# A change to a kernel

A Trainium2 kernel in raw Bass for eight cores. Each change is traced through the code before it is run; then its result is given, and at the end why.

## The inputs

From the reference program:

~~~python
D_MODEL = 2048
BATCH = 2
SEQ = 4096
DEPTH = 1
HEAD_DIM = 128
N_HEADS = D_MODEL // HEAD_DIM
N_MOBA_HEADS = N_HEADS // 2
N_FOX_HEADS = N_HEADS - N_MOBA_HEADS
W_MOBA = N_MOBA_HEADS * HEAD_DIM
W_FOX = N_FOX_HEADS * HEAD_DIM
IN_COLS = 3 * W_MOBA + 3 * W_FOX + N_FOX_HEADS
MOBA_BLOCK = 256
MOBA_TOPK = 3
MOBA_Q_CHUNK = 32
FOX_Q_BLOCK = 128
FOX_GATE_BIAS = 2.0
ROPE_THETA = 10000.0
N_MEM = 256
N_XATTN_HEADS = 4
XATTN_DIM = N_XATTN_HEADS * HEAD_DIM
D_FF = 5632
CONV_WIDTH = 3
RMS_EPS = 1e-6
NEG = -1e30
SCALE = 1.0 / math.sqrt(HEAD_DIM)
def setup_inputs(seed: int = 0) -> dict:
    key = jax.random.key(seed)
    ks = jax.random.split(key, 20)
    f32 = jnp.float32
    def nrm(k, shape, fan_in):
        return jax.random.normal(k, shape, f32) * (fan_in ** -0.5)
    def gain(k, shape):
        return 1.0 + 0.02 * jax.random.normal(k, shape, f32)
    return {
        "x": jax.random.normal(ks[0], (BATCH, SEQ, D_MODEL), f32),
        "mem": jax.random.normal(ks[1], (BATCH, N_MEM, D_MODEL), f32),
        "attn_norm_g": gain(ks[2], (DEPTH, D_MODEL)),
        "w_in": nrm(ks[3], (DEPTH, D_MODEL, IN_COLS), D_MODEL),
        "b_f": FOX_GATE_BIAS + 0.1 * jax.random.normal(ks[4], (DEPTH, N_FOX_HEADS), f32),
        "w_o": nrm(ks[5], (DEPTH, W_MOBA + W_FOX, D_MODEL), W_MOBA + W_FOX),
        "xattn_norm_g": gain(ks[6], (DEPTH, D_MODEL)),
        "mem_norm_g": gain(ks[7], (DEPTH, D_MODEL)),
        "w_cq": nrm(ks[8], (DEPTH, D_MODEL, XATTN_DIM), D_MODEL),
        "w_ckv": nrm(ks[9], (DEPTH, D_MODEL, 2 * XATTN_DIM), D_MODEL),
        "w_co": nrm(ks[10], (DEPTH, XATTN_DIM, D_MODEL), XATTN_DIM),
        "ffn_norm_g": gain(ks[11], (DEPTH, D_MODEL)),
        "w_up": nrm(ks[12], (DEPTH, D_MODEL, 2 * D_FF), D_MODEL),
        "conv_w": nrm(ks[13], (DEPTH, CONV_WIDTH, 2 * D_FF), CONV_WIDTH),
        "conv_b": 0.02 * jax.random.normal(ks[14], (DEPTH, 2 * D_FF), f32),
        "w_down": nrm(ks[15], (DEPTH, D_FF, D_MODEL), D_FF),
        "final_norm_g": gain(ks[16], (D_MODEL,)),
    }
~~~

## The kernel

This version passes the check below. Parts that the changes do not touch are left out, as marked.

~~~python
import numpy as np
import ml_dtypes
import concourse.bass as bass
import concourse.mybir as mybir
from concourse.bass_utils import run_bass_kernel_spmd
F32 = mybir.dt.float32
BF16 = mybir.dt.bfloat16
AF = mybir.ActivationFunctionType
ALU = mybir.AluOpType
AX = mybir.AxisListType
NPBF = ml_dtypes.bfloat16
D = 2048
KC = 16
NH = 16
SQ = 258
NQ = 4 * SQ
NX = 4 * 1026
SCALE = 1.0 / float(np.sqrt(128.0))
NEGM = -30000.0
DFF = 5632
NFC = 44
CW = 344
ORDER = [0, 8, 1, 2, 3] + list(range(9, 16)) + [4, 5, 6, 7]
MOBA = [h < 8 for h in ORDER]
MI = [sum(MOBA[:p]) for p in range(NH)]
FI = [p - MI[p] for p in range(NH)]
MAC = []
for _s in range(4):
    MAC += [(_s, 4 * _s)] + [(_s, b) for b in range(4 * _s + 4) if b != 4 * _s]
ENDS = [3, 11, 23, 39]
NM = 40
def _nfix(i):
    s, b = MAC[i]
    return int(b == 4 * s or b == 4 * s + 3 or b == 4 * s - 1)
FIXES = [sum(_nfix(k) for k in range(i)) for i in range(NM + 1)]
ROPE = [('K', 0), ('Q', 0), ('K', 1), ('K', 2), ('Q', 1), ('K', 3), ('K', 4), ('Q', 2), ('K', 5), ('K', 6), ('Q', 3), ('K', 7)]
SEQ = "K0 V0 Q0 K1 V1 K2 V2 Q1 K3 V3 K4 V4 Q2 K5 K6 V5 Q3 K7 V6 G0 V7 T0 T1".split()
MEM_A = 6
NT = 32
PRO = {NT + 3: ['T0', 'T1']}
for _g in range(8):
    PRO[4 * _g + 4] = ['K%d' % _g] + (['v%d' % (_g - 1)] if 1 <= _g < 7 else [])
    PRO[4 * _g + 5] = ['V%d' % _g] + (['G0'] if _g == 7 else [])
    PRO[4 * _g + 6] = ['z%d' % _g] + (['Q%d' % (_g // 2)] if _g % 2 == 0 else [])
    if _g < 6:
        PRO[4 * _g + 7] = ['k%d' % _g]
NPRO = NT + 4
ROPE_PRO = {r: next(n for n in PRO if kind + str(i) in PRO[n]) for r, (kind, i) in enumerate(ROPE)}
UNITS = [(int(u[0] in 'kv'), u[0].upper(), int(u[1])) for _n in sorted(PRO) for u in PRO[_n] if u[0] != 'z']
NU0 = len(UNITS)
STEPS = {1: {3: [('Q', 0, 2, None)], 5: [('Q', 1, 2, None)], 8: [('K', 6, 0, None)], 9: [('K', 6, 1, None)], 12: [('Q', 2, 2, None)],
             15: [('K', 7, 0, None)], 16: [('K', 7, 1, None)], 19: [('Q', 3, 2, None)],
             22: [('V', 6, 0, None)], 23: [('V', 6, 1, None)], 26: [('V', 7, 0, None)], 27: [('V', 7, 1, None)]}}
UNITS += [(1, kind, idx) for k in sorted(STEPS[1]) for kind, idx, half, pr in STEPS[1][k] if half]
for _p in range(2, NH):
    seq = [u for u in SEQ if MOBA[_p] or u[0] not in 'GT']
    if _p == MEM_A:
        seq = seq[:seq.index('V3')] + ['S0'] + seq[seq.index('V3'):]
    if MEM_A < _p <= MEM_A + 4:
        seq = seq + ['M%d' % (2 * (_p - MEM_A - 1)), 'M%d' % (2 * (_p - MEM_A - 1) + 1)]
    UNITS += [(_p, u[0], int(u[1])) for u in seq]
    step, at = 1, {}
    pend = None
    for u in seq:
        kind, idx = u[0], int(u[1])
        rope = MOBA[_p] and kind in 'KQ'
        if kind in 'KV':
            at.setdefault(step, []).append((kind, idx, 0, pend))
            at.setdefault(step + 1, []).append((kind, idx, 1, None))
            step += 2
            pend = ROPE.index((kind, idx)) if rope else None
        elif kind == 'Q':
            at.setdefault(step, []).append((kind, idx, 2, pend))
            step += 1
            pend = ROPE.index((kind, idx)) if rope else None
        elif kind == 'M':
            at.setdefault(38 + idx % 2, []).append((kind, idx, 2, None))
        else:
            at.setdefault(step if kind == 'T' else step - 1, []).append((kind, idx, 2, None))
    STEPS[_p] = at
UNO = {u: i for i, u in enumerate(UNITS)}
BANK, PREV = [], []
_last = {}
for _i, _u in enumerate(UNITS):
    b = (0, 1, 4, 5)[_i % 4] if _i < NU0 else (_i - NU0) % 2
    BANK.append(b)
    PREV.append(_last.get(b))
    _last[b] = _i
UDONE = lambda p, kind, idx: UNO[(p, kind, idx)] + 1
LASTU = [max(i for i, u in enumerate(UNITS) if u[0] == p) + 1 for p in range(NH)]
VS = [u for u in UNITS if u[1] == 'V']
VN = {u: i + 1 for i, u in enumerate(VS)}
KQ1 = [u[1:] for u in UNITS if u[0] == 1 and u[1] in 'KQ']
KQN = lambda p, kind, idx: 12 * FI[p] + (KQ1.index((kind, idx)) if p == 1 else ROPE.index((kind, idx))) + 1
XB = ['MABCNABC'[n % 8] for n in range(24)] + list('MBNCMSNM')
XPREV = [max([m for m in range(n) if XB[m] == XB[n]], default=None) for n in range(NT)]
XUSE = [XB[:n + 1].count(XB[n]) for n in range(NT)]
STG = [('w', 0, 0), ('w', 0, 2), ('p', 1, 0), ('p', 1, 2), ('w', 0, 1), ('x', 29, 0), ('w', 1, 1), ('w', 1, 0), ('w', 1, 2)]
for _p in range(NH - 2):
    if _p == MEM_A - 1:
        STG += [('s', 0, 0), ('s', 1, 0), ('n', 0, 0), ('n', 1, 0)]
    if MEM_A <= _p < MEM_A + 4:
        STG += [('m', 2 * (_p - MEM_A), 0), ('m', 2 * (_p - MEM_A) + 1, 0)]
    STG += [('w', _p + 2, 1), ('w', _p + 2, 0), ('w', _p + 2, 2)]
STGNO = {u: i for i, u in enumerate(STG)}
CASTNO = {u: sum(v[0] in 'wmp' for v in STG[:i]) + 1 for u, i in STGNO.items()}
NCAST = sum(v[0] in 'wmp' for v in STG)
def wfirst(p, kind, idx):
    if p == 1:
        return {('K', 0): ('p', 1, 0), ('V', 0): ('p', 1, 2), ('Q', 0): ('w', 1, 1), ('K', 6): ('w', 1, 0), ('V', 6): ('w', 1, 2)}.get((kind, idx))
    return ('w', p, 'KQV'.index(kind)) if idx == 0 else None
WS = [('o', c, 0) for c in range(16)] + [('q', h, 0) for h in range(4)] + [('c', k, 0) for k in range(4)]
WS += [('u', c, g) for c in range(NFC) for g in range(2)] + [('d', c, q) for c in range(16) for q in range(4)]
WSNO = {u: i for i, u in enumerate(WS)}
def _ws_eng(u):
    if u[0] == 'o':
        return 'pool' if u[1] < 3 else 'act'
    if u[0] == 'q':
        return 'act'
    if u[0] == 'c':
        return 'pool'
    if u[0] == 'u':
        return 'pool' if u[2] == 0 or u[1] < 2 else 'act'
    return 'pool' if u[2] % 2 == 0 else 'act'
WSENG = [_ws_eng(u) for u in WS]
WSVAL = [WSENG[:i + 1].count(WSENG[i]) for i in range(len(WS))]
YPOOL = [0, 1, 2, 3, 4]
YDVE = list(range(5, 16))
YORD = [5, 6, 0, 7, 8, 1, 9, 10, 2, 11, 12, 3, 13, 14, 4, 15]
RING2 = [('q', 0, h) for h in range(4)]
for _cg in range(3):
    for _h in range(4):
        if _cg < 2:
            RING2.append(('q', _cg + 1, _h))
        if _cg >= 1:
            RING2 += [('c', _cg - 1, 4 * _h + k) for k in range(4)]
RING2 += [('c', 2, c) for c in range(16)]
R2NO = {u: i for i, u in enumerate(RING2)}
def build_program():
    nc = bass.Bass("TRN2", target_bir_lowering=False, dynamic_dma_scratch_size=512)
    pe, act, dve, pool, sp = nc.tensor, nc.scalar, nc.vector, nc.gpsimd, nc.sync
    def din(name, shape, dt=F32):
        return nc.dram_tensor(name, list(shape), dt, kind="ExternalInput").ap()
    xo_d = din("xo", [4, 128, KC * 130]); xr_d = din("xr", [28, 128, KC * 128]); xh_d = din("xh", [4, 128, 4 * NQ])
    mem_d = din("memT", [2, 128, 8 * 256])
    gains_d = din("gains", [128, 5 * 16])
    wh_d = din("wh", [NH, 3, 128, KC * 128]); wz_d = din("wz", [128, KC * 8])
    wo_d = din("wo", [16, 128, KC * 128]); wcq_d = din("wcq", [4, 128, KC * 128]); wckv_d = din("wckv", [8, 128, KC * 128])
    wco_d = din("wco", [4, 128, D]); wup_d = din("wup", [NFC, 2, 128, KC * 128]); wdn_d = din("wdn", [16, 4, 128, 11 * 128])
    csk_d = din("csk", [8, 128, 1024]); csq_d = din("csq", [4, 128, 2 * SQ])
    convw_d = din("convw", [128, 88 * 3]); convb_d = din("convb", [128, 88]); bf_d = din("bfr", [128, 8])
    kbias_d = din("kbias", [128, 32]); halov_d = din("halov", [128, 1]); order_d = din("order4", [128, 128]); trif_d = din("trif", [128, 128])
    pastb_d = din("pastbias", [128, 144]); past01_d = din("past01", [128, 144], BF16); own01_d = din("own01", [128, 144], BF16)
    identb_d = din("identb", [128, 128], BF16); rperm_d = din("rperm", [128, 128], BF16); onesb_d = din("onesb", [128, 128], BF16)
    onesf_d = din("onesf", [128, 128]); triext_d = din("triext", [128, 130], BF16); hm_d = din("hm", [128, 4], BF16)
    esel_d = din("esel", [128, 16 * 128], BF16)
    y_d = nc.dram_tensor("y", [16, 128, 1024], F32, kind="ExternalOutput").ap()
    mixT_d = nc.dram_tensor("mixT_d", [NH, 128, NQ], BF16, kind="Internal").ap()
    hres_d = nc.dram_tensor("hres_d", [16, 128, NQ], F32, kind="Internal").ap()
# ... lines 160 to 168 left out
    s_yout = sem("y_out")
    s_wc, s_wpool, s_wact = sem("head_weights"), sem("w_by_pool"), sem("w_by_act")
    s_eps, s_sq, s_sum, s_ln, s_rs, s_xn, s_mem0 = (sem(n) for n in ("eps", "sq", "sumsq", "ln", "rstd", "xn", "masks_clear"))
    s_z, s_zb, s_ze, s_sp, s_cum, s_Tb, s_E, s_Es, s_C = (sem(n) for n in ("z", "zb", "zexp", "softplus", "cum_psum", "totals", "E_psum", "E", "C"))
# ... lines 173 to 186 left out
    def place(name, shape, dt, off=None):
        n = int(np.prod(shape[1:])) * (4 if dt == F32 else 2)
        if off is None:
            off = top[0]
            top[0] = (off + n + 31) // 32 * 32
        return nc.alloc_sbuf_tensor_at("sb_" + name, list(shape), dt, offset=off), off
    def new(name, shape, dt):
        return place(name, shape, dt)[0]
    def over(name, shape, dt, off):
        return place(name, shape, dt, off)[0]
# ... lines 197 to 239 left out
    kT, V, qT, maskT = [kT0, kT1], [V0_, V1_], [q0, q1], [m0, m1]
# ... lines 241 to 248 left out
    XCOL = {'A': 1540, 'B': 1668, 'C': 1796}
# ... lines 250 to 283 left out
    a3 = [aXg + 4096 * c for c in range(8)] + [aK1 + 4096 * c for c in range(4)] + [aQ, aQ + 4128, aCs, aCs + 4128]
    h3 = [over("h3_%d" % c, [128, 1024], F32, a3[c]) for c in range(16)]
    sq3 = [over("sq3_%d" % i, [128, 1024], F32, aX + 4096 * i) for i in range(2)]
    acc3 = over("acc3", [128, 1024], F32, aMisc)
    rstd3 = over("rstd3", [128, 1024], F32, aK2)
    pst = nc.alloc_psum_tensor("ps", [128, 8 * 512], F32)
    ps = pst[:].rearrange("p (b n) -> p b n", b=8)
    psb = pst[:].bitcast(BF16).rearrange("p (b n) -> p b n", b=8)
    gain = lambda k, c: gains[:, k, c:c + 1]
    G_ATTN, G_MEM, G_X, G_FFN, G_FIN = range(5)
    xcol = lambda n: (1026 * (n // 8) + (0 if n % 8 == 0 else 2 + 128 * (n % 8)), 130 if n % 8 == 0 else 128)
    kcol = lambda g: 1026 * (g // 2) + 2 + 512 * (g % 2)
    vcol = lambda kt: 1026 * (kt // 8) + 2 + 128 * (kt % 8)
    RN = lambda p, r: 12 * MI[p] + r
    def xtile(n, q):
        b, w = XB[n], xcol(n)[1]
        if b == 'N':
            return xtN[q][:]
        t = {'M': xtM, 'S': xtS}.get(b)
        return t[:, 8 * q:8 * q + 8, 0:w] if t is not None else xv[:, 8 * q:8 * q + 8, XCOL[b]:XCOL[b] + 128]
    def xt_in(e, n):
        if XB[n] == 'S':
            e.wait_ge(s_stg, 16 * (STGNO[('x', 29, 0)] + 1))
        else:
            e.wait_ge(s_xt['MABCN'.index(XB[n])], (32 if XB[n] == 'N' else 16) * XUSE[n])
    rope_n = lambda r: 512 if ROPE[r][0] == 'K' else SQ
    def bank_free(e, i):
        if PREV[i] is None:
            return
        p, kind, idx = UNITS[PREV[i]]
        if kind in 'KQ':
            if MOBA[p]:
                e.wait_ge(s_rot, RN(p, ROPE.index((kind, idx))) + 1)
            else:
                e.wait_ge(s_kq, KQN(p, kind, idx))
        elif kind == 'V':
            e.wait_ge(s_V, VN[(p, 'V', idx)])
        elif kind == 'G':
            e.wait_ge(s_gm, MI[p] + 1)
        elif kind == 'T':
            e.wait_ge(s_mT, 3 * MI[p] + (1 if idx == 0 else 3))
        elif kind == 'S':
            e.wait_ge(s_mln, 1)
        else:
            e.wait_ge(s_kv2, idx + 1)
    def ws_cast(e, u):
        w = WSNO[u]
        e.wait_ge(s_wpool if WSENG[w] == 'pool' else s_wact, WSVAL[w])
    def sp_x(n):
        b = XB[n]
        if XPREV[n] is not None:
            sp.wait_ge(s_xn, XPREV[n] + 1)
        if n % 8 == 0:
            sp.dma_start(out=xtM[:], in_=xo_d[n // 8].rearrange("p (k c) -> p k c", k=KC)).then_inc(s_xt[0], 16)
            return
        src = xr_d[7 * (n // 8) + n % 8 - 1].rearrange("p (k c) -> p k c", k=KC)
        if b == 'S':
            sp.wait_ge(s_wc, CASTNO[('w', 0, 1)])
            sp.dma_start(out=xtS[:], in_=src).then_inc(s_stg, 16)
        elif b == 'N':
            for q in range(2):
                sp.dma_start(out=xtN[q][:], in_=src[:, 8 * q:8 * q + 8, :]).then_inc(s_xt[4], 16)
        else:
            dst = xtM[:, :, 0:128] if b == 'M' else xv[:, :, XCOL[b]:XCOL[b] + 128]
            sp.dma_start(out=dst, in_=src).then_inc(s_xt['MABC'.index(b)], 16)
    def sp_stage(u):
        i = STGNO[u]
        if i:
            pk, pi, pj = STG[i - 1]
            if pk in 'wmp':
                sp.wait_ge(s_wc, CASTNO[STG[i - 1]])
            elif pk == 'x':
                sp.wait_ge(s_xn, pi + 1)
            elif pk == 's':
                sp.wait_ge(s_msq, pi + 1)
            else:
                sp.wait_ge(s_memn, pi + 1)
        kind, a, b = u
        src = wh_d[a, b] if kind in 'wp' else (wckv_d[a] if kind == 'm' else mem_d[a])
        sp.dma_start(out=stage[:], in_=src).then_inc(s_stg, 16)
    def sp_cs(p, r):
        R = RN(p, r)
        if R >= 2:
            sp.wait_ge(s_rope, R - 1)
        if p == 12 and r < 2:
            sp.wait_ge(s_unit, UDONE(MEM_A + 4, 'M', 7))
        kind, i = ROPE[r]
        if kind == 'K':
            sp.dma_start(out=cs[R % 2][:], in_=csk_d[i]).then_inc(s_cs[R % 2], 16)
        else:
            sp.dma_start(out=cs[R % 2][:, 0:2 * SQ], in_=csq_d[i]).then_inc(s_cs[R % 2], 16)
    def sp_mix(e):
        p, s = e // 4, e % 4
        sp.wait_ge(s_mix, e + 1)
        sp.dma_start(out=mixT_d[p, :, SQ * s:SQ * (s + 1)], in_=mixo[e % 2][:]).then_inc(s_mixout[e % 2], 16)
    def sp_ws(u):
        w = WSNO[u]
        kind, a, b = u
        if w >= 3:
            ws_cast(sp, WS[w - 3])
        elif w < 2:
            sp.wait_ge(s_pv, NM * 15)
        else:
            sp.wait_ge(s_wc, NCAST)
        n = 11 * 128 if kind == 'd' else 2048
        src = {'o': wo_d, 'q': wcq_d, 'c': wco_d}[kind][a] if kind in 'oqc' else (wup_d[a, b] if kind == 'u' else wdn_d[a, b])
        sp.dma_start(out=ws[w % 3][:, 0:n], in_=src).then_inc(s_ws[w % 3], 16)
    def sp_before():
        sp_x(0)
        for t_, d_ in [(identb, identb_d), (rperm, rperm_d), (onesb, onesb_d), (triext, triext_d), (hm, hm_d), (halov, halov_d), (onesf, onesf_d),
                       (gains, gains_d.rearrange("p (a b) -> p a b", a=5)), (trif, trif_d), (order4, order_d), (bfr, bf_d),
                       (wzf, wz_d.rearrange("p (a b) -> p a b", a=KC)), (kbias, kbias_d.rearrange("p (a b) -> p a b", a=4))]:
            sp.dma_start(out=t_[:], in_=d_).then_inc(s_const, 16)
        sp_x(1)
        sp_stage(('w', 0, 0))
        for n in range(2, NPRO):
            if n < NT:
                sp_x(n)
            if n == 3:
                sp_cs(0, 0)
                sp_cs(0, 1)
            if n in (4, 6, 7, 8):
                sp_stage(STG[(4, 6, 7, 8).index(n) + 1])
            if n == 12:
                sp.wait_ge(s_eps, 2)
                for t_, d_ in [(pastb, pastb_d), (past01, past01_d), (own01, own01_d)]:
                    sp.dma_start(out=t_[:], in_=d_).then_inc(s_const2, 16)
            for r in range(2, 12):
                if ROPE_PRO[r - 2] + 5 == n:
                    sp_cs(0, r)
        sp.wait_ge(s_xn, NT)
        sp.dma_start(out=esel[:], in_=esel_d).then_inc(s_esel, 16)
        for b in (1, 0, 2):
            sp_stage(('w', 1, b))
    def sp_heads():
        rope_end = {}
        for k, items in STEPS[2].items():
            for kind, i, half, pr in items:
                if pr is not None:
                    rope_end[pr] = k
        for p in range(NH - 1):
            a = p + 1
            for k in range(NM):
                if MOBA[a]:
                    for r in range(2, 12):
                        if rope_end[r - 2] + 1 == k:
                            sp_cs(a, r)
                if p == MEM_A - 1 and k in (1, 4, 8, 24):
                    sp_stage({1: ('s', 0, 0), 4: ('s', 1, 0), 8: ('n', 0, 0), 24: ('n', 1, 0)}[k])
                if MEM_A <= p < MEM_A + 4 and k in (2, 6):
                    sp_stage(('m', 2 * (p - MEM_A) + (k == 6), 0))
                if p + 2 < NH and k in (28 if p == MEM_A - 1 else 12, 32, 35):
                    sp_stage(('w', p + 2, {32: 0, 35: 2}[k] if k >= 32 else 1))
                if k in (7, 15, 27):
                    sp_mix(4 * p + (7, 15, 27).index(k))
                if k == 3 and p:
                    sp_mix(4 * p - 1)
                if k == 38 and a + 1 < NH and MOBA[a + 1]:
                    sp_cs(a + 1, 0)
                    sp_cs(a + 1, 1)
            if p == 10:
                sp.wait_ge(s_unit, UDONE(MEM_A + 4, 'M', 7))
                sp.dma_start(out=esel[:], in_=esel_d).then_inc(s_esel, 16)
        sp_mix(59)
        sp.wait_ge(s_unit, LASTU[15])
        for i in range(2):
            sp.wait_ge(s_mixout[i], 16 * 30)
        sp.dma_start(out=mixT[:, 0:15, :], in_=mixT_d[0:15].rearrange("h p n -> p h n")).then_inc(s_mixin, 16)
        for i in range(3):
            sp_ws(('o', i, 0))
            sp.dma_start(out=hT[:, 4 * i:4 * i + 4, :], in_=xh_d[i].rearrange("p (k c) -> p k c", k=4)).then_inc(s_hin[i], 16)
        sp.dma_start(out=hT[:, 12:16, :], in_=xh_d[3].rearrange("p (k c) -> p k c", k=4)).then_inc(s_hin[3], 16)
    def sp_after():
        for c in range(3, 16):
            sp_ws(('o', c, 0))
            if c == 4:
                sp.wait_ge(s_mix, 64)
                sp.dma_start(out=convw[:], in_=convw_d.rearrange("p (a b) -> p a b", b=3)).then_inc(s_conv, 16)
                sp.dma_start(out=convb[:], in_=convb_d).then_inc(s_conv, 16)
        for h in range(4):
# ... lines 464 to 466 left out
        for c in range(NFC):
            sp_ws(('u', c, 0))
            sp_ws(('u', c, 1))
            if 2 <= c < 10:
                for i in range(2 * (c - 2), 2 * (c - 2) + 2):
                    sp.wait_ge(s_h2, 33 + i)
                    sp.dma_start(out=hres_d[i], in_=hT[:, i, :]).then_inc(s_hout, 16)
        for q in range(4):
            sp_ws(('d', 0, q))
        sp.wait_ge(s_hout, 256)
        sp.wait_ge(s_u, 2 * NFC)
        sp.wait_ge(s_aT, 2 * NFC)
        for c in range(16):
            src = hres_d[c].rearrange("p (s n) -> p s n", s=4)[:, :, 2:SQ]
            sp.dma_start(out=h3[c][:].rearrange("p (s n) -> p s n", s=4), in_=src).then_inc(s_hback[c], 16)
            if c + 1 < 16:
                for q in range(4):
                    sp_ws(('d', c + 1, q))
        for half in range(2):
            for i, c in enumerate(YORD):
                if c in YPOOL:
                    sp.wait_ge(s_yp, len(YPOOL) * half + YPOOL.index(c) + 1)
                else:
                    sp.wait_ge(s_y, len(YDVE) * half + YDVE.index(c) + 1)
                sp.dma_start(out=y_d[c][:, 512 * half:512 * half + 512], in_=h3[c][:, 512 * half:512 * half + 512]).then_inc(s_yout, 16)
        sp.wait_ge(s_yout, 512)
    def pool_cast(u):
        kind, a, b = u
        pool.wait_ge(s_stg, 16 * (STGNO[u] + 1))
        if kind == 'p':
            pool.tensor_copy(out=wvp if b else wkp, in_=stage[:].rearrange("p (a b) -> p a b", a=KC)).then_inc(s_wc, 1)
        elif kind == 'w':
            if a:
                pool.wait_ge(s_unit, UDONE(a - 1, 'KQV'[b], (7, 3, 7)[b]))
            pool.tensor_copy(out=(wk, wq, wvv)[b][:].rearrange("p a b -> p (a b)"), in_=stage[:]).then_inc(s_wc, 1)
        else:
            if a < 2:
                pool.wait_ge(s_pv, NM * (MEM_A - 1))
            else:
                pool.wait_ge(s_unit, UDONE(MEM_A + a // 2, 'M', a - 2))
            pool.tensor_copy(out=wm[a % 2][:].rearrange("p a b -> p (a b)"), in_=stage[:]).then_inc(s_wc, 1)
    def pool_cos(p, r):
        R, n = RN(p, r), rope_n(r)
        pool.wait_ge(s_cs[R % 2], 16 * (R // 2 + 1))
        pool.wait_ge(s_kbf, R + 1)
        pool.tensor_tensor(out=cs[R % 2][:, 0:n], in0=kbf[R % 2][:, 0:n], in1=cs[R % 2][:, 0:n], op=ALU.mult).then_inc(s_cos, 1)
    def pool_ws(u, dst):
        w = WSNO[u]
        pool.wait_ge(s_ws[w % 3], 16 * (w // 3 + 1))
        pool.tensor_copy(out=dst, in_=ws[w % 3][:, 0:(11 * 128 if u[0] == 'd' else 2048)]).then_inc(s_wpool, 1)
    def flat(t):
        return t.rearrange("p a b -> p (a b)")
    def pool_before():
        pool.memset(tiny[:], 1e-30)
        pool.memset(epsc[:], 1e-6).then_inc(s_eps, 1)
        pool.wait_ge(s_const, 16 * 13)
        pool.tensor_copy(out=wzb[:], in_=wzf[:]).then_inc(s_eps, 1)
        for u in STG[0:5]:
            pool_cast(u)
        for n in range(NPRO):
            for u in PRO.get(n, []):
                if u[0] in 'KQ':
                    pool_cos(0, ROPE.index((u[0], int(u[1]))))
        pool.wait_ge(s_xn, NT)
        for i in range(2):
            pool.memset(maskT[i][:], 0.0).then_inc(s_mem0, 1)
        for b in (1, 0, 2):
            pool_cast(('w', 1, b))
    def pool_heads():
        for p in range(NH - 1):
            a = p + 1
            for k in range(NM):
                for kind, i, half, pr in STEPS[a].get(k, []):
                    if MOBA[a] and kind in 'KQ' and half:
                        pool_cos(a, ROPE.index((kind, i)))
                if MEM_A <= p < MEM_A + 4 and k in (6, 10):
                    pool_cast(('m', 2 * (p - MEM_A) + (k == 10), 0))
                if p + 2 < NH and k in (31, 34, 37):
                    pool_cast(('w', p + 2, {31: 1, 34: 0, 37: 2}[k]))
            if p == 10:
                pool.wait_ge(s_unit, UDONE(MEM_A + 4, 'M', 7))
                for i in range(2):
                    pool.memset(maskT[i][:], 0.0).then_inc(s_mclr, 1)
    def pool_after():
        for c in range(3):
            if c == 0:
                pool.wait_ge(s_unit, LASTU[15])
            pool_ws(('o', c, 0), flat(wob[c][:]))
        pool.wait_ge(s_pv, NM * 16)
        for c in range(16):
            pool.wait_ge(s_h1, c + 1)
            pool.tensor_scalar(out=xg[:, c, :], in0=hT[:, c, :], scalar1=gain(G_X, c), scalar2=None, op0=ALU.mult).then_inc(s_xg, 1)
            pool.wait_ge(s_sq1, c + 1)
            if c == 0:
                pool.tensor_copy(out=acc1[:], in_=sq1[0][:]).then_inc(s_acc, 1)
            else:
                pool.wait_ge(s_acc, c)
                pool.tensor_tensor(out=acc1[:], in0=acc1[:], in1=sq1[c % 2][:], op=ALU.add).then_inc(s_acc, 1)
        pool.wait_ge(s_wo, 16)
        for k in range(4):
            pool_ws(('c', k, 0), wco[:, k, :])
        for cg in range(3):
            for c in range(16):
                if c == 0:
                    pool.wait_ge(s_r2, R2NO[('q', cg, 3)] + 1)
                pool.wait_ge(s_h2, 16 * cg + c + 1)
                pool.tensor_scalar(out=xg[:, c, CW * cg:CW * (cg + 1)], in0=hT[:, c, CW * cg:CW * (cg + 1)], scalar1=gain(G_FFN, c), scalar2=None, op0=ALU.mult).then_inc(s_xg2, 1)
            if cg < 2:
                pool.wait_ge(s_acc, 16)
                pool_ws(('u', cg, 0), flat(wg[cg][:]))
                pool_ws(('u', cg, 1), flat(wu[cg][:]))
        for c in range(2, NFC):
            pool.wait_ge(s_u, 2 * (c - 1))
            pool_ws(('u', c, 0), flat(wg[c % 2][:]))
        for c in range(16):
            for q in (0, 2):
                if c == 1:
                    pool.wait_ge(s_u, 2 * NFC)
# ... lines 585 to 597 left out
    def pool_acc3(c):
        pool.wait_ge(s_sq3, c + 1)
        if c == 0:
            pool.tensor_copy(out=acc3[:], in_=sq3[0][:]).then_inc(s_acc3, 1)
        else:
            pool.wait_ge(s_acc3, c)
            pool.tensor_tensor(out=acc3[:], in0=acc3[:], in1=sq3[c % 2][:], op=ALU.add).then_inc(s_acc3, 1)
    def pe_perm(p, r):
        R, n = RN(p, r), rope_n(r)
        i = UNO[(p,) + ROPE[r]]
        pe.wait_ge(s_kbf, R + 1)
        pe.matmul(ps[:, BANK[i], 0:n], lhsT=rperm[:], rhs=kbf[R % 2][:, 0:n], start=True, stop=True).then_inc(s_perm, 1)
    def pe_rows(p, kind, idx, lo, hi):
        i = UNO[(p, kind, idx)]
        w, c0, n = (wkp if p == 1 and idx < 6 else wk, kcol(idx), 512) if kind == 'K' else (wq, 1026 * idx, SQ)
        for kc in range(lo, hi):
            ins = pe.matmul(ps[:, BANK[i], 0:n], lhsT=w[:, kc, :], rhs=xnT[:, kc, c0:c0 + n], start=(kc == 0), stop=(kc == KC - 1))
        if hi == KC:
            ins.then_inc(s_unit, 1)
    def pe_vtiles(p, idx, lo, hi):
        i = UNO[(p, 'V', idx)]
        w = wvp if p == 1 and idx < 6 else wvv
        for t in range(lo, hi):
            c0 = vcol(4 * idx + t)
            for kc in range(KC):
                ins = pe.matmul(ps[:, BANK[i], 128 * t:128 * t + 128], lhsT=xnT[:, kc, c0:c0 + 128], rhs=w[:, kc, :], start=(kc == 0), stop=(kc == KC - 1))
        if hi == 4:
            ins.then_inc(s_unit, 1)
    def pe_gate(p):
        i = UNO[(p, 'G', 0)]
        bank_free(pe, i)
        pe.wait_ge(s_ksumb, 8 * (MI[p] + 1))
        pe.wait_ge(s_rope, 12 * (MI[p] + 1))
        for t in range(9):
            c0 = min(128 * t, NQ - 128)
            ins = pe.matmul(ps[:, BANK[i], 16 * t:16 * t + 16], lhsT=qT[p % 2][:, c0:c0 + 128], rhs=ksumb[:], start=True, stop=True)
        ins.then_inc(s_unit, 1)
    def pe_maskT(p, idx):
        i = UNO[(p, 'T', idx)]
        bank_free(pe, i)
        pe.wait_ge(s_maskv, MI[p] + 1)
        for t in range(4 * idx, 4 + 5 * idx):
            ins = pe.transpose(out=psb[0:32, BANK[i], 128 * (t - 4 * idx):128 * (t - 4 * idx) + 128], in_=maskv[:, t, :], identity=identb[:])
        ins.then_inc(s_unit, 1)
    def pe_memsum():
        i = UNO[(MEM_A, 'S', 0)]
        bank_free(pe, i)
        pe.wait_ge(s_msq, 2)
        for kc in range(KC):
            ins = pe.matmul(ps[:, BANK[i], 0:256], lhsT=onesb[:], rhs=memn[:, kc, :], start=(kc == 0), stop=(kc == KC - 1))
        ins.then_inc(s_unit, 1)
    def pe_mem(p, m):
        i = UNO[(p, 'M', m)]
        bank_free(pe, i)
        pe.wait_ge(s_wc, CASTNO[('m', m, 0)])
        pe.wait_ge(s_memn, 2)
        if m < 4:
# ... lines 655 to 661 left out
    def pe_piece(p, kind, idx, half, pr):
        if kind in 'KQV':
            if half != 1:
                bank_free(pe, UNO[(p, kind, idx)])
                if wfirst(p, kind, idx):
                    pe.wait_ge(s_wc, CASTNO[wfirst(p, kind, idx)])
            if half == 1:
                if kind == 'K':
# ... lines 670 to 717 left out
    def pe_pv(n):
# ... lines 719 to 731 left out
        P = Pb[n % 3]
# ... lines 733 to 736 left out
    def pe_denom(e):
        pe.wait_ge(s_dh, e + 1)
        pe.wait_ge(s_dsb, e)
        pe.matmul(ps[:, 7, 0:SQ], lhsT=onesf[:], rhs=dh[:], start=True, stop=True).then_inc(s_D, 1)
    def pe_before():
        pe.wait_ge(s_const, 16 * 13)
        for n in range(NPRO):
            if n < NT:
# ... lines 745 to 747 left out
                for q in range(2):
# ... lines 749 to 751 left out
                    ins.then_inc(s_sum, 1)
            for u in PRO.get(n - 1, []):
                if u[0] in 'KQ':
                    pe_perm(0, ROPE.index((u[0], int(u[1]))))
            for u in PRO.get(n, []):
                a, kind, i = int(u[0] in 'kv'), u[0].upper() if u[0] in 'kv' else u[0], int(u[1])
                if kind == 'K':
# ... lines 759 to 769 left out
                elif kind == 'V':
                    bank_free(pe, UNO[(a, 'V', i)])
                    if i == 0:
                        pe.wait_ge(s_wc, CASTNO[wfirst(a, 'V', 0)])
                    pe_vtiles(a, i, 0, 4)
                else:
                    pe_piece(0, kind, i, 2, None)
    def pe_decay():
        pe.wait_ge(s_sp, 1)
        pe.matmul(ps[:, 6, 0:256], lhsT=trif[:], rhs=flat(spz[:]), start=True, stop=True)
        for a in range(2):
            ins = pe.matmul(ps[:, 7, 128 * a:128 * a + 128], lhsT=flat(spz[:, 4 * a:4 * a + 4, :]), rhs=onesf[:], start=True, stop=True)
        ins.then_inc(s_cum, 1)
        pe.wait_ge(s_Tb, 1)
        for a in range(2):
            ins = pe.matmul(ps[:, 6, 256 + 128 * a:384 + 128 * a], lhsT=Tb[:, a, :], rhs=order4[:], start=True, stop=True)
        ins.then_inc(s_E, 1)
    def pe_heads():
# ... lines 788 to 791 left out
        for p in range(NH):
            for k in range(NM):
# ... lines 794 to 796 left out
                if p + 1 < NH:
                    for kind, i, half, pr in STEPS[p + 1].get(k, []):
                        pe_piece(p + 1, kind, i, half, pr)
                if n >= 2 and (n - 2) % NM in ENDS:
                    pe_denom(4 * ((n - 2) // NM) + ENDS.index((n - 2) % NM))
                if n:
                    pe_pv(n - 1)
        pe_pv(NM * NH - 1)
        pe_denom(63)
    def pe_q2(cg, h):
        v = R2NO[('q', cg, h)]
        if v >= 2:
            pe_ring2_free(v - 2)
        if cg == 0:
            ws_cast(pe, ('q', h, 0))
        for kc in range(KC):
            if v == 0:
                pe.wait_ge(s_xg, kc + 1)
            ins = pe.matmul(ps[:, 6 + v % 2, 0:CW], lhsT=wcq[:, h, kc, :], rhs=xg[:, kc, CW * cg:CW * (cg + 1)], start=(kc == 0), stop=(kc == KC - 1))
        ins.then_inc(s_r2, 1)
    def pe_ring2_free(v):
        kind, cg, i = RING2[v]
        if kind == 'q':
            pe.wait_ge(s_q2, 4 * cg + i + 1)
        else:
            pe.wait_ge(s_h2, 16 * cg + i + 1)
    def pe_co(cg, c):
        v = R2NO[('c', cg, c)]
        pe_ring2_free(v - 2)
        if c == 0:
            pe.wait_ge(s_o2n, 4 * cg + 4)
            if cg == 0:
                ws_cast(pe, ('c', 3, 0))
        for k in range(4):
            ins = pe.matmul(ps[:, 6 + v % 2, 0:CW], lhsT=wco[:, k, 128 * c:128 * c + 128], rhs=o2T[:, k, CW * cg:CW * (cg + 1)], start=(k == 0), stop=(k == 3))
        ins.then_inc(s_r2, 1)
    def pe_sum2(cg, c):
        pe.wait_ge(s_sqb, 16 * cg + c + 1)
        if c == 0 and cg == 2:
            pe.wait_ge(s_ln2, 1)
        pe.matmul(ps[:, 2 + cg % 2, 0:CW], lhsT=onesb[:], rhs=sqb[(16 * cg + c) % 4][:], start=(c == 0), stop=(c == 15)).then_inc(s_sum2, 1)
# ... lines 838 to 954 left out
    def pe_sum3(half, src, k):
        if k:
            pe.wait_ge(s_sq3, 14 + 2 * half + k)
        ins = pe.matmul(ps[:, 2 + half, :], lhsT=onesf[:], rhs=src[:, 512 * half:512 * half + 512], start=(k == 0), stop=(k == 2))
        if k == 2:
            ins.then_inc(s_sum3, 1)
    def act_kq(p, kind, idx):
        i = UNO[(p, kind, idx)]
        r = ROPE.index((kind, idx))
        n = 512 if kind == 'K' else SQ
        act.wait_ge(s_unit, i + 1)
        if MOBA[p]:
            R = RN(p, r)
# ... lines 968 to 974 left out
    def act_v(p, idx):
        i = UNO[(p, 'V', idx)]
        act.wait_ge(s_unit, i + 1)
        act.activation(out=flat(V[p % 2][:, 4 * idx:4 * idx + 4, :]), in_=ps[:, BANK[i], :], func=AF.Copy).then_inc(s_V, 1)
    def act_mem(p, m):
        i = UNO[(p, 'M', m)]
        act.wait_ge(s_unit, i + 1)
        if m < 4:
            act.activation(out=K2T[:, m, :], in_=ps[:, BANK[i], 0:256], func=AF.Copy).then_inc(s_kv2, 1)
        else:
            act.activation(out=V2[:, :, 128 * (m - 4):128 * (m - 3)], in_=ps[:, BANK[i], 0:256].rearrange("p (a b) -> p a b", a=2), func=AF.Copy).then_inc(s_kv2, 1)
# ... lines 986 to 1005 left out
    def act_osb(e):
        act.wait_ge(s_pv, NM * (e // 4) + ENDS[e % 4] + 1)
        if e:
            act.wait_ge(s_mix, e)
        act.activation(out=osb[:], in_=ps[:, 6, 0:SQ], func=AF.Copy).then_inc(s_osb, 1)
    def act_recip(e):
        act.wait_ge(s_D, e + 1)
        act.wait_ge(s_mix, e)
        act.activation(out=dsb[:], in_=ps[:, 7, 0:SQ], func=AF.Ln, bias=tiny[:]).then_inc(s_dsb, 1)
        act.wait_ge(s_dsb, e + 1)
        act.activation(out=dsb[:], in_=dsb[:], func=AF.Exp, scale=-1.0).then_inc(s_rec, 1)
    def act_square(n, q):
        w = xcol(n)[1]
        xt_in(act, n)
        if n:
            act.wait_ge(s_sum, 2 * n + q - 1)
        act.activation(out=sq[q][:, :, 0:w], in_=xtile(n, q), func=AF.Square).then_inc(s_sq, 1)
    def act_gain(n):
        w = xcol(n)[1]
        if n == 0:
            act.wait_ge(s_const, 16 * 13)
        act.wait_ge(s_sq, 2 * n + 1)
        for kc in range(4):
            ins = act.activation(out=xtile(n, 0)[:, kc, :], in_=xtile(n, 0)[:, kc, :], func=AF.Copy, scale=gain(G_ATTN, kc))
        ins.then_inc(s_xgain, 1)
    def act_rstd(n):
        w = xcol(n)[1]
        act.wait_ge(s_sum, 2 * n + 2)
        if n >= 2:
            act.wait_ge(s_xn, n - 1)
        act.activation(out=rs[n % 2][:, 0:w], in_=ps[:, 2 + n % 2, 0:w], func=AF.Ln, scale=1.0 / D, bias=epsc[:]).then_inc(s_ln, 1)
        act.wait_ge(s_ln, n + 1)
        act.activation(out=rs[n % 2][:, 0:w], in_=rs[n % 2][:, 0:w], func=AF.Exp, scale=-0.5).then_inc(s_rs, 1)
    def act_before():
        act.wait_ge(s_eps, 1)
        for n in range(NPRO + 1):
            if n < NT:
                act_square(n, 0)
                act_square(n, 1)
            for u in PRO.get(n - 1, []):
                if u[0] in 'KQ':
                    act_kq(0, u[0], int(u[1]))
# ... lines 1048 to 1054 left out
    def act_decay():
        act.wait_ge(s_zb, 1)
        act.activation(out=spz[:], in_=spz[:], func=AF.Exp, scale=-1.0).then_inc(s_ze, 1)
        act.wait_ge(s_ze, 1)
        act.activation(out=spz[:], in_=spz[:], func=AF.Ln, bias=1.0).then_inc(s_sp, 1)
    def act_heads():
        act_decay()
        act_exp(0)
        for p in range(NH):
            for k in range(NM):
# ... lines 1065 to 1067 left out
                if p + 1 < NH:
                    a = p + 1
                    for kind, i, half, pr in STEPS[a].get(k, []):
                        if kind in 'KQ' and half:
                            act_kq(a, kind, i)
# ... lines 1073 to 1086 left out
                if n >= 2 and (n - 2) % NM in ENDS:
                    act_recip(4 * ((n - 2) // NM) + ENDS.index((n - 2) % NM))
                if n and (n - 1) % NM in ENDS:
                    act_osb(4 * ((n - 1) // NM) + ENDS.index((n - 1) % NM))
        act_osb(63)
        act_recip(63)
    def act_ws(u, dst):
        w = WSNO[u]
        act.wait_ge(s_ws[w % 3], 16 * (w // 3 + 1))
        act.activation(out=dst, in_=ws[w % 3][:, 0:(11 * 128 if u[0] == 'd' else 2048)], func=AF.Copy).then_inc(s_wact, 1)
    def act_co(cg, c):
        m = 16 * cg + c
        act.wait_ge(s_h2, m + 1)
        if m >= 4:
            act.wait_ge(s_sum2, m - 3)
        act.activation(out=sqb[m % 4][:], in_=hT[:, c, CW * cg:CW * (cg + 1)], func=AF.Square).then_inc(s_sqb, 1)
    def act_rstd2(cg):
        act.wait_ge(s_sum2, 16 * (cg + 1))
        act.activation(out=rstd2[:, CW * cg:CW * (cg + 1)], in_=ps[:, 2 + cg % 2, 0:CW], func=AF.Ln, scale=1.0 / D, bias=epsc[:]).then_inc(s_ln2, 1)
        act.wait_ge(s_ln2, cg + 1)
        act.activation(out=rstd2[:, CW * cg:CW * (cg + 1)], in_=rstd2[:, CW * cg:CW * (cg + 1)], func=AF.Exp, scale=-0.5).then_inc(s_rs2, 1)
# ... lines 1108 to 1186 left out
    def act_rstd3(half):
        cols = rstd3[:, 512 * half:512 * half + 512]
        act.wait_ge(s_sum3, half + 1)
        act.activation(out=cols, in_=ps[:, 2 + half, :], func=AF.Ln, scale=1.0 / D, bias=epsc[:]).then_inc(s_ln3, 1)
        act.wait_ge(s_ln3, half + 1)
        act.activation(out=cols, in_=cols, func=AF.Exp, scale=-0.5).then_inc(s_rs3, 1)
    def dve_rope(p, r):
        dve_rot(p, r)
        dve_ropesum(p, r)
        dve_ksum(p, r)
    def dve_rot(p, r):
        R, n = RN(p, r), rope_n(r)
        kind, idx = ROPE[r]
        i = UNO[(p, kind, idx)]
        c = cs[R % 2]
        dve.wait_ge(s_perm, R + 1)
        dve.wait_ge(s_cs[R % 2], 16 * (R // 2 + 1))
        dve.tensor_tensor(out=c[:, n:2 * n], in0=ps[:, BANK[i], 0:n], in1=c[:, n:2 * n], op=ALU.mult).then_inc(s_rot, 1)
    def rope_dst(p, r):
        kind, idx = ROPE[r]
        return kT[p % 2][:, 512 * idx:512 * idx + 512] if kind == 'K' else qT[p % 2][:, SQ * idx:SQ * (idx + 1)]
    def dve_ropesum(p, r):
        R, n = RN(p, r), rope_n(r)
        c = cs[R % 2]
        dve.wait_ge(s_cos, R + 1)
        dve.wait_ge(s_rot, R + 1)
        dve.tensor_tensor(out=rope_dst(p, r), in0=c[:, 0:n], in1=c[:, n:2 * n], op=ALU.add).then_inc(s_rope, 1)
    def dve_ksum(p, r):
        kind, idx = ROPE[r]
        if kind == 'K':
            dve.wait_ge(s_rope, RN(p, r) + 1)
            with nc.allow_low_precision("block sums feed a bf16 matmul"):
                dve.tensor_reduce(out=ksumb[:, 2 * idx:2 * idx + 2], in_=rope_dst(p, r).rearrange("p (b k) -> p b k", k=256), axis=AX.X, op=ALU.add).then_inc(s_ksumb, 1)
# ... lines 1220 to 1237 left out
    def dve_maskT(p, idx):
        i = UNO[(p, 'T', idx)]
        m = maskT[p % 2]
        dve.wait_ge(s_unit, i + 1)
        if p == 0:
            dve.wait_ge(s_mem0, 2)
        if p == 12:
            dve.wait_ge(s_mclr, 2)
        dve.tensor_copy(out=m[0:32, 512 * idx:512 * idx + 512], in_=psb[0:32, BANK[i], 0:512]).then_inc(s_mT, 1)
        if idx:
            dve.tensor_copy(out=m[0:32, 1024:NQ], in_=psb[0:32, BANK[i], 632:640]).then_inc(s_mT, 1)
    def dve_fix(n):
        p, i = n // NM, n % NM
        s, blk = MAC[i]
        P = Pb[n % 3]
# ... lines 1253 to 1267 left out
    def dve_fb(p):
        f = FI[p]
        b = fb[p % 2]
        if p > 1:
            dve.wait_ge(s_P, NM * (p - 1))
        dve.wait_ge(s_C, 3)
        for s in range(4):
            dve.tensor_scalar(out=b[:, 32 * s:32 * s + 8 * s + 8], in0=Cc[:, f, 0:8 * s + 8], scalar1=eref[:, f, s:s + 1], scalar2=None, op0=ALU.subtract).then_inc(s_fb, 1)
        dve.wait_ge(s_fb, 5 * f + 4)
        diag = b[:].rearrange("p (s q) -> p s q", q=40)[:, :, 0:8]
        dve.tensor_tensor(out=diag, in0=diag, in1=kbias[:], op=ALU.add).then_inc(s_fb, 1)
    def dve_dadd(n):
        P = Pb[n % 3]
# ... lines 1281 to 1292 left out
        if i in ENDS:
            e = 4 * (n // NM) + ENDS.index(i)
            dve.wait_ge(s_da, n + 1)
            if e:
                dve.wait_ge(s_D, e)
            dve.tensor_tensor(out=dh[:], in0=dacc[:, 0, :], in1=dacc[:, 1, :], op=ALU.add).then_inc(s_dh, 1)
    def dve_slot(e):
        p, s = e // 4, e % 4
        dve.wait_ge(s_rec, e + 1)
        dve.wait_ge(s_osb, e + 1)
        if 2 <= e < 62:
            dve.wait_ge(s_mixout[e % 2], 16 * (e // 2))
        dve.tensor_tensor(out=mixo[e % 2][:] if p < 15 else mixT[:, 15, SQ * s:SQ * (s + 1)], in0=osb[:], in1=dsb[:], op=ALU.mult).then_inc(s_mix, 1)
    def dve_norm(n):
        c0, w = xcol(n)
        dve.wait_ge(s_rs, n + 1)
        if n == 30:
            dve.wait_ge(s_unit, UDONE(1, 'V', 5))
        if n >= 24:
            dve.wait_ge(s_xn, n)
        for kc in range(4, KC):
            dve.scalar_tensor_tensor(out=xnT[:, kc, c0:c0 + w], in0=xtile(n, kc // 8)[:, kc % 8, :], scalar=gain(G_ATTN, kc), in1=rs[n % 2][:, 0:w], op0=ALU.mult, op1=ALU.mult)
        dve.wait_ge(s_xgain, n + 1)
        dve.tensor_tensor(out=xnT[:, 0:4, c0:c0 + w], in0=xtile(n, 0)[:, 0:4, :], in1=rs[n % 2][:, 0:w].unsqueeze(1).to_broadcast([128, 4, w]), op=ALU.mult).then_inc(s_xn, 1)
    def dve_before():
        dve.wait_ge(s_const, 16 * 13)
        dve.memset(maskv[:], 0.0)
        for n in range(1, NPRO + 1):
            if n <= NT:
                dve_norm(n - 1)
            for u in PRO.get(n - 1, []):
                if u[0] in 'KQ':
                    dve_rope(0, ROPE.index((u[0], int(u[1]))))
            if n == NT + 2:
                dve_choose(0)
# ... lines 1328 to 1341 left out
    def dve_heads():
        rope_at = {pr: k for k, items in STEPS[2].items() for kind, i, half, pr in items if pr is not None}
        dve_fix(0)
        for p in range(NH):
            for k in range(NM):
# ... lines 1347 to 1350 left out
                if p + 1 < NH:
# ... lines 1352 to 1357 left out
                    for r in range(11):
                        if MOBA[a] and rope_at[r] + 1 == k:
                            dve_ropesum(a, r)
                    for kind, i, half, pr in STEPS[a].get(k, []):
                        if pr == 11:
                            dve_rope(a, pr)
# ... lines 1364 to 1376 left out
                if n >= 3 and (n - 3) % NM in ENDS:
                    dve_slot(4 * ((n - 3) // NM) + ENDS.index((n - 3) % NM))
        dve_slot(63)
    def dve_q2(cg, h):
        v = R2NO[('q', cg, h)]
        dve.wait_ge(s_r2, v + 1)
        dve.wait_ge(s_rs1, 1)
        dve.tensor_tensor(out=q2T[:, h, CW * cg:CW * (cg + 1)], in0=ps[:, 6 + v % 2, 0:CW], in1=rstd1[:, CW * cg:CW * (cg + 1)], op=ALU.mult).then_inc(s_q2, 1)
    def dve_co(cg, c):
        v = R2NO[('c', cg, c)]
        dve.wait_ge(s_r2, v + 1)
        hs = hT[:, c, CW * cg:CW * (cg + 1)]
        dve.tensor_tensor(out=hs, in0=ps[:, 6 + v % 2, 0:CW], in1=hs, op=ALU.add).then_inc(s_h2, 1)
# ... lines 1390 to 1413 left out
    def dve_gate(it):
        c, pr = it // 2, it % 2
        dve.wait_ge(s_sg, it + 1)
        dve.wait_ge(s_tap0, 2 * it + 2)
        if it == 32:
            dve.wait_ge(s_hout, 256)
        dve.tensor_tensor(out=aT_slot[c][:, 512 * pr:512 * pr + 512].rearrange("p (a b) -> p a b", a=2), in0=sg[it % 2][:], in1=ygu[it % 2][1][:], op=ALU.mult).then_inc(s_aT, 1)
# ... lines 1421 to 1454 left out
    def dve_y(half):
        dve.wait_ge(s_rs3, half + 1)
        dve.wait_ge(s_sq3, 16 + 2 * half)
        for c in YDVE:
            hs = h3[c][:, 512 * half:512 * half + 512]
            dve.scalar_tensor_tensor(out=hs, in0=hs, scalar=gain(G_FIN, c), in1=rstd3[:, 512 * half:512 * half + 512], op0=ALU.mult, op1=ALU.mult).then_inc(s_y, 1)
# ... lines 1461 to 1466 left out
_CACHE = {}
def _rope_tables(pos):
    half = 64
    inv = (np.float32(10000.0) ** (-(np.arange(half, dtype=np.float32)) / np.float32(half))).astype(np.float32)
    ang = (pos.astype(np.float32)[None, :] * inv[:, None]).astype(np.float32)
    c = np.cos(ang).astype(np.float32)
    s = np.sin(ang).astype(np.float32)
    return np.concatenate([c, c], axis=0), np.concatenate([-s, s], axis=0)
def _parts(a, n):
    return np.ascontiguousarray(a.reshape(n, 128, -1).transpose(1, 0, 2).reshape(128, -1))
def _core_inputs(j, xb, shared):
# ... lines 1478 to 1504 left out
    kb = np.tile(np.repeat((1.0 - valid) * NEGM, 2), 4)
# ... lines 1506 to 1522 left out
    rep = lambda a: np.ascontiguousarray(np.tile(np.asarray(a, np.float32).reshape(1, -1), (128, 1)))
# ... lines 1524 to 1528 left out
def kernel(x, mem, attn_norm_g, w_in, b_f, w_o, xattn_norm_g, mem_norm_g, w_cq, w_ckv, w_co, ffn_norm_g,
# ... lines 1530 to 1550 left out
    shared = {
# ... lines 1552 to 1560 left out
        "bfr": np.ascontiguousarray(np.tile(f(b_f).reshape(1, 8), (128, 1))),
# ... lines 1562 to 1586 left out
~~~

## The check

Each version is built for the chip and then run in the instruction-level simulator with its race detector on. The run must end, and the outputs must be finite and agree with the reference within bounds. A version can fail by a data race, a semaphore race, a deadlock, NaN or inf, wrong values, a read of memory that it has not written, or a refusal by the build. The simulator fills memory that was never written with NaN and refuses most reads of bytes that still belong to an earlier tile.

## Change 1, to the kernel above

~~~diff
--- before.py
+++ after.py
@@ -39,11 +39,10 @@
 NT = 32
 PRO = {NT + 3: ['T0', 'T1']}
 for _g in range(8):
-    PRO[4 * _g + 4] = ['K%d' % _g] + (['v%d' % (_g - 1)] if 1 <= _g < 7 else [])
-    PRO[4 * _g + 5] = ['V%d' % _g] + (['G0'] if _g == 7 else [])
-    PRO[4 * _g + 6] = ['z%d' % _g] + (['Q%d' % (_g // 2)] if _g % 2 == 0 else [])
-    if _g < 6:
-        PRO[4 * _g + 7] = ['k%d' % _g]
+    PRO[4 * _g + 4] = ['K%d' % _g] + (['k5'] if _g == 6 else [])
+    PRO[4 * _g + 5] = ['V%d' % _g] + (['G0'] if _g == 7 else []) + (['v5'] if _g == 6 else [])
+    PRO[4 * _g + 6] = ['z%d' % _g] + (['k%d' % (_g - 1)] if 1 <= _g < 6 else [])
+    PRO[4 * _g + 7] = PRO.get(4 * _g + 7, []) + (['Q%d' % (_g // 2)] if _g % 2 == 0 else []) + (['v%d' % (_g - 1)] if 1 <= _g < 6 else [])
 NPRO = NT + 4
 ROPE_PRO = {r: next(n for n in PRO if kind + str(i) in PRO[n]) for r, (kind, i) in enumerate(ROPE)}
 UNITS = [(int(u[0] in 'kv'), u[0].upper(), int(u[1])) for _n in sorted(PRO) for u in PRO[_n] if u[0] != 'z']
@@ -95,7 +94,7 @@
 XB = ['MABCNABC'[n % 8] for n in range(24)] + list('MBNCMSNM')
 XPREV = [max([m for m in range(n) if XB[m] == XB[n]], default=None) for n in range(NT)]
 XUSE = [XB[:n + 1].count(XB[n]) for n in range(NT)]
-STG = [('w', 0, 0), ('w', 0, 2), ('p', 1, 0), ('p', 1, 2), ('w', 0, 1), ('x', 29, 0), ('w', 1, 1), ('w', 1, 0), ('w', 1, 2)]
+STG = [('w', 0, 0), ('w', 0, 2), ('w', 0, 1), ('p', 1, 0), ('p', 1, 2), ('x', 29, 0), ('w', 1, 1), ('w', 1, 0), ('w', 1, 2)]
 for _p in range(NH - 2):
     if _p == MEM_A - 1:
         STG += [('s', 0, 0), ('s', 1, 0), ('n', 0, 0), ('n', 1, 0)]
@@ -338,7 +337,7 @@
             return
         src = xr_d[7 * (n // 8) + n % 8 - 1].rearrange("p (k c) -> p k c", k=KC)
         if b == 'S':
-            sp.wait_ge(s_wc, CASTNO[('w', 0, 1)])
+            sp.wait_ge(s_wc, CASTNO[('p', 1, 2)])
             sp.dma_start(out=xtS[:], in_=src).then_inc(s_stg, 16)
         elif b == 'N':
             for q in range(2):
@@ -402,8 +401,8 @@
             if n == 3:
                 sp_cs(0, 0)
                 sp_cs(0, 1)
-            if n in (4, 6, 7, 8):
-                sp_stage(STG[(4, 6, 7, 8).index(n) + 1])
+            if n in (4, 6, 8, 9):
+                sp_stage(STG[(4, 6, 8, 9).index(n) + 1])
             if n == 12:
                 sp.wait_ge(s_eps, 2)
                 for t_, d_ in [(pastb, pastb_d), (past01, past01_d), (own01, own01_d)]:
@@ -521,9 +520,11 @@
         pool.memset(epsc[:], 1e-6).then_inc(s_eps, 1)
         pool.wait_ge(s_const, 16 * 13)
         pool.tensor_copy(out=wzb[:], in_=wzf[:]).then_inc(s_eps, 1)
-        for u in STG[0:5]:
+        for u in STG[0:3]:
             pool_cast(u)
         for n in range(NPRO):
+            if n in (5, 6):
+                pool_cast(STG[n - 2])
             for u in PRO.get(n, []):
                 if u[0] in 'KQ':
                     pool_cos(0, ROPE.index((u[0], int(u[1]))))
~~~

### Trace

1. Hunks in order.
 - PRO: the prologue placement of units. K units keep 4g+4 and V units 4g+5. Q moves from 4g+6 to 4g+7. Head 1's k0..k4 move to 4g+6 for g=1..5, v0..v4 to 4g+7, k5 to 28, v5 to 29. UNITS, BANK, PREV, VN, KQ1 and ROPE_PRO derive from it.
 - STG: ('w',0,1) moves ahead of ('p',1,0) and ('p',1,2). STGNO and CASTNO follow.
 - sp_x: the wait for xtS (tile 29) names ('p',1,2).
 - sp_before: the stage loads go at n = 4, 6, 8, 9.
 - pool_before: three casts come first, and STG[3] and STG[4] are cast at loop n = 5 and 6.

2. PRO by hand. g=0: 4:[K0], 5:[V0], 6:[z0], 7:[Q0]. g=1: 8:[K1], 9:[V1], 10:[z1,k0], 11:[v0]. g=2: 12:[K2], 13:[V2], 14:[z2,k1], 15:[Q1,v1]. g=3: 16,17, 18:[z3,k2], 19:[v2]. g=4: 20:[K4], 21:[V4], 22:[z4,k3], 23:[Q2,v3]. g=5: 24,25, 26:[z5,k4], 27:[v4]. g=6: 28:[K6,k5], 29:[V6,v5], 30:[z6], 31:[Q3]. g=7: 32:[K7], 33:[V7,G0], 34:[z7], 35:?
 The dict starts with 35: ['T0','T1']. At g=7, PRO[35] = PRO.get(35) + [] + [], because g is odd and g<6 fails. T0 and T1 survive. NPRO is 36, so key 35 is reached.

3. Does the unit set stay whole? Before: k0..k5 and v0..v5, with 8 K, 8 V, 4 Q, G0, T0 and T1. Now k0..k4 plus k5, and v0..v4 plus v5. The count is 8+8+4+3+12 = 35 = NU0 in both. The later banks use (_i-NU0)%2, so they do not shift.

4. Order among rope units: is it still the ROPE order? ROPE: K0,Q0,K1,K2,Q1,K3,K4,Q2,K5,K6,Q3,K7. Steps: K0 4, Q0 7, K1 8, K2 12, Q1 15, K3 16, K4 20, Q2 23, K5 24, K6 28, Q3 31, K7 32. It is monotone. s_kbf, s_perm, s_rot, s_cos and s_rope are counted in that order, so R+1 keeps its meaning.

5. Data dependence on xnT. Q0 reads columns 1026*0..+258, which are tiles 0 (130 columns) and 1. Q1 reads tiles 8 and 9; at n=15 these are long normalised. K_g reads tiles 4g..4g+3; k_{g-1} at 4g+6 reads older tiles. k5 (tiles 20..23) at 28 and v5 at 29 are later than tile 23's norm. The PE waits for K are in left-out lines 759 to 769; V6 at 29 follows K6's wait on the same tiles. For the moved k units the tiles are older than those of the preceding K, and for the moved Q units they are among them. Closed for x data.

6. cs loads: sp_cs(0,r) at n = ROPE_PRO[r-2]+5. r=2: 9, r=3: Q0 7+5=12, r=4: 13, r=5: 17, r=6: 20, r=7: 21, r=8: 25, r=9: 28, r=10: 29, r=11: ROPE_PRO[9]=28, so 33. NPRO=36 covers all, and r ascends. Each waits s_rope >= R-1.
 Is the SP blocked in a cycle? At n=12 SP first does sp_x(12), which needs tile XPREV's norm. XB[12]='N', and its previous N is tile 4, so s_xn >= 5. Then sp_cs(0,3) waits s_rope >= 2, which is Q0's rope. DVE does dve_rope(Q0) at loop n=8 (PRO[n-1], n=7), after dve_norm(7). Tile 7 and earlier are loaded before SP reaches n=12. It needs the Q0 weight: the third stage load, at n=6. Satisfied.
 r=2 at n=9 waits s_rope >= 1: K0 at DVE n=5, after norm(4). r=6 at 20 waits s_rope >= 5 (Q1 at 15, DVE loop 16, norm 15). r=9 at 28: Q2 at 23, DVE loop 24, norm 23. r=11 at 33: s_rope >= 10, K6 at DVE loop 29. All lie behind tiles already loaded.

7. Stage order on SP. STG: 0 w00, 1 w02, 2 w01, 3 p10, 4 p12, 5 x29, 6 w11, 7 w10, 8 w12. Index 1 at n=4 waits cast w00 (CASTNO 1). Index 2 at n=6 waits CASTNO 2. Index 3 at n=8 waits CASTNO 3 (w01), a cast among the first three, which depend only on s_stg and s_const. Index 4 at n=9 waits CASTNO 4, the p10 cast at pool loop n=5.
 Pool before that cast: n=4 runs pool_cos(0,0) for K0, waiting s_cs[0] >= 16 (SP n=3) and s_kbf >= 1. K0 on PE needs w00, tiles 0..3 and perhaps s_xn values near 4; ACT act_kq runs at loop n=5, after squares of tile 5. Tile 5 is loaded at SP n=5, before n=9. So p10's cast does not depend on SP n>=9. No cycle.
 p12's cast at pool n=6: PRO[6]=['z0'], and PRO[5]=['V0'], so only K0's cos precedes it. Its load is at SP n=9. Pool then reaches Q0's cos at n=7, after the p12 cast.

8. Does Q0's cos now wait for the p12 load at SP n=9, and does SP before or at n=9 need Q0's rope? At n=9 SP does sp_x(9) first: XB[9]='A', previous A is tile 1, s_xn >= 2. Then stage index 4, then sp_cs(0,2) needs s_rope >= 1, K0 only. K0's rope needs cos 0, which is before the p casts. sp_x(8): XB 'M', previous tile 0. sp_x(7): 'C' previous 3, s_xn >= 4. DVE norm(3) occurs at loop n=4, before any rope. sp_x(11): 'C', previous 7, s_xn >= 8: norm(7) at DVE loop 8, before dve_rope(Q0). sp_x(10): 'B', previous 6. Index 3 at n=8 needs w01 only. No cycle.

9. Are wkp and wvp, the p cast destinations, overlays of something live? `pool.tensor_copy(out=wvp if b else wkp, ...)` carries no wait besides s_stg. The placements are in left-out lines. These casts run later than before, and their readers k0 (PE 10) and v0 (11) move later too. The earlier casts ran straight after w02; the new ones wait behind K0's cos, so a previous owner gets more time. Later users of those bytes are the next question: k5 reads wkp at 28 and v5 reads wvp at 29.

10. Who overwrites them? dve_norm(30) waits `UDONE(1, 'V', 5)`, which suggests wkp/wvp share bytes with xnT columns of tiles 30 and 31. Before, v5 lay at 28 (g=6) and k5 at 27. Now v5 is at PE loop 29. PE loop 29 does sum(29), then perms of PRO[28], then V6, then v5. Does anything on PE before v5 need norm(30)? K6 at 28 needs tiles 24..27. V6 needs the same. sum(29) needs squares of 29. DVE norm(30) is at loop 31; the DVE rope of K6 is at loop 29. PE's perm for K6 needs kbf from ACT loop 29. ACT loop 29 first squares tile 29, loaded by SP n=29. No dependence on norm(30) up to v5.
 SP before: tile 29 is 'S', waiting CASTNO('p',1,2)=5 and XPREV None. SP n=29 also runs sp_cs(0,10), s_rope >= 9, which is K5 at 24. Closed.
 The wait is exact: UNO(1,'V',5)+1 counts s_unit in PE order. k5 precedes v5, so the wait covers both.

11. Is s_unit in PE order? UNITS follows sorted(PRO) and list order, and PE iterates `for u in PRO.get(n, [])`. Case 'V' is printed; for 'K' the line `if kind == 'K':` opens left-out lines 759 to 769, which hold K and z. Units of head 1 with Q1 first at 15: UNITS has Q1 then v1; PE does pe_piece(0,'Q') then pe_vtiles(1). Order agrees. ACT evacuation for head 1's k and v sits in left-out lines 1048 to 1054, and the V counter VN must match its order: V units V0 5, V1 9, v0 11, V2 13, v1 15, and so on. A loop over PRO[n-1] for k and v in list order matches.

12. Does ACT evacuate K/Q in one pass and k/v in another at the same step? At 28 [K6,k5] and 15 [Q1,v1], 23 [Q2,v3], 29 [V6,v5]. V6 and v5 both increment s_V, in list order. K6 uses s_kbf, k5 uses s_kq. The old PRO also mixed [K,v] at 4g+4. Mixing K with k and V with v in one step is new: is there a bank or evacuation cycle? BANK rotates over four banks, so bank_free refers to a unit four earlier, which always lies at least one step back: for v5, the units before it are V6, k5, K6, and four earlier v4 (27). For G0 at 33: preceding V7, K7, Q3, v5 (29). For T0 and T1 at 35: T1's four earlier is K7.

13. bank_free for a K/Q predecessor in head 0 waits s_rot RN+1, done by DVE loop step+1. PE perms of PRO[n-1] run before the units of n. Unit at step n four back: Q0 is index 2, then K1, V1, k0, v0: v0 (11) index 6 reuses Q0's bank. v0 waits s_rot >= 2; perm Q0 was issued at PE loop 8. K1 index 3 at 8 reuses nothing. k0 index 5 reuses V0. k1 index 9 (V2 8, K2 7) reuses k0. Fine, with no unit waiting on a perm not yet issued: K6 index 22.. its fourth predecessor is at 24 or 25. For Q3 (31): predecessors v5, V6, k5, K6 at 28, perm at PE 29. Fine.

14. KQ1 and KQN: k order k0..k5 then STEPS[1] Q0.. remains. PE prologue weight waits use wfirst for V; `CASTNO[wfirst(a,'V',0)]` gives 2 for w02 and 5 for p12. For Q0, pe_piece waits CASTNO w01 = 3. For k0, CASTNO 4 by the left-out K lines. Counts are in pool cast order. At the tail, w11 cast waits UDONE(0,'Q',3), w10 `UDONE(0,'K',7)`, w12 UDONE(0,'V',7): unchanged names.

15. stage and xtS: xtS shares stage, and tile 29 waits cast 5, the last reader. act reads it at s_stg >= 16*6, SP order index 5. pool_cast index 4 waits s_stg >= 80, with one load in flight at a time. Closed. Index 6 waits s_xn >= 30.

16. dve_choose(0) at NT+2=34 uses G0 at 33, unchanged. pe_gate waits s_rope >= 12: K7 at DVE loop 33, perm at PE 33 before G0. The DVE tail is likewise unaltered.

17. Q0's weights: stage load at n=6 rather than 8, used at 7; wq's placement is not printed in full. wq is cast earlier than before by two casts, so an overlay on early constants would matter, but no wait or line shows one. The act_before and pe_before K lines are left out, and remain the main uncertainty. The riskiest new access is v5's read of wvp at 29 against norm(31), closed by `dve.wait_ge(s_unit, UDONE(1, 'V', 5))` already ahead of norm(30). The forecast is a pass.

Verdict before the run: it passes the check (chance of passing: 80 in 100).

### Result

The version passed the check.

## Why change 1 passed

A near version deadlocked:

~~~text
DeadlockException: Deadlock detected!
simulate(): machine quiescent with 5 timeline(s) still parked — deadlock:
  Core 0: SP waits for DVE, DVE waits for PL, PL waits for SP.
  Core 0: SP is stuck at I-252 (EventSemaphore, just before kernel.py:347): xn (Sem147) is 5 and must be >= 6. DVE I-35440 (TensorTensor, kernel.py:1315) would add 1, but comes 19 instructions after I-35421, where DVE is stuck; 26 more instructions would add to it.
[cut]
~~~

From that version to this one:

~~~diff
--- before.py
+++ after.py
@@ -521,7 +521,9 @@
         pool.wait_ge(s_const, 16 * 13)
         pool.tensor_copy(out=wzb[:], in_=wzf[:]).then_inc(s_eps, 1)
-        for u in STG[0:5]:
+        for u in STG[0:3]:
             pool_cast(u)
         for n in range(NPRO):
+            if n in (5, 6):
+                pool_cast(STG[n - 2])
             for u in PRO.get(n, []):
                 if u[0] in 'KQ':
~~~

The easiest place to break is the Pool queue ahead of K0's `pool_cos`. The p12 load is issued at SP's n = 9, after `sp_x(9)`. Tile 9 uses slot 'A', last held by tile 5, so SP first waits `s_xn` >= 6. That count comes from `dve_norm(5)` at DVE loop 6, behind K0's rope at loop 5, whose `dve_ropesum` waits `s_cos` >= 1.

The near version casts all of `STG[0:5]` before the Pool loop. Pool then waits for the p12 load before K0's cos, which closes SP, DVE, Pool. The message agrees: xn is 5 and must be >= 6. Counting 19 instructions back from norm(5)'s last TensorTensor lands on the `s_cos` wait in K0's ropesum: the other ropesum wait, its add, the ksum wait and reduce, the rs wait, 12 products and the xgain wait lie between. The printed part does not name Pool's wait, but p12's `s_stg` count is the only one on Pool's way to K0's cos whose transfer SP, held in `sp_x(9)`, has not yet issued.

The passing version holds Pool to `for u in STG[0:3]` and casts the rest under `if n in (5, 6)`. K0's cos, at n = 4, precedes both. Q0's cos at n = 7 follows p12's cast, but `sp_x(9)` needs only norm(5), which precedes Q0's rope at DVE loop 8. The rule comes from the code's in-order waits and the message.

On a chip. No chip run of this version is shown, and a pass in the simulator leaves that open.

The trace in hindsight. The forecast was right. Steps 7 and 8 decided it: K0's cos precedes both late casts, and nothing up to p12's load needs Q0's rope.

Step 8 is false in "previous A is tile 1, s_xn >= 2": `XB[5]` is also 'A', so the previous is tile 5 and the wait is `s_xn` >= 6, the very wait in the near version's message. The conclusion survives because norm(5) comes before Q0's rope. Step 13 is false in "K6 index 22": recounted, K6 is unit 25 and its fourth predecessor is K5, at step 24.

Steps 9, 11, 14 and 17 rested partly on left-out lines; the pass settles in the simulator their doubts about overlays and evacuation order.

To carry over. When staged loads move later on one queue, check that no cast waiting for them sits on an in-order queue ahead of work that the loader's own buffer-reuse wait needs, with the previous slot holder recomputed for each tile.
